# A change to a kernel

A Trainium2 kernel in raw Bass. Each change is traced through the code before it is run; then its result is given, and at the end why.

## The inputs

From the reference program:

~~~python
D_MODEL = 1024
BATCH = 1
SEQ = 512
DEPTH = 1
MLA_HEADS = 8
MLA_NOPE = 64
MLA_ROPE = 32
MLA_V = 64
MLA_QK = MLA_NOPE + MLA_ROPE
MLA_Q_RANK = 384
MLA_KV_RANK = 256
ROPE_THETA = 10000.0
NSA_HEADS = 8
NSA_KV_HEADS = 2
NSA_GROUP = NSA_HEADS // NSA_KV_HEADS
NSA_HEAD_DIM = 64
N_BRANCH = 3
CMP_BLOCK = 32
CMP_STRIDE = 16
CMP_HIDDEN = 128
SEL_BLOCK = 64
SEL_TOP_N = 16
WINDOW = 512
FORCE_SCORE = 1e4
REL_BUCKETS = 32
REL_MAX_DIST = 128
D_FF = 4 * D_MODEL
Q_BLOCK = 128
SEL_Q_BLOCK = 64
EPS = 1e-6
MLA_OUT = MLA_HEADS * MLA_V
NSA_OUT = NSA_HEADS * NSA_HEAD_DIM
MIX_WIDTH = MLA_OUT + NSA_OUT
IN_SPLIT_SIZES = (MLA_Q_RANK, MLA_KV_RANK, MLA_ROPE, NSA_HEADS * NSA_HEAD_DIM,
                  2 * N_BRANCH * NSA_KV_HEADS * NSA_HEAD_DIM, N_BRANCH * NSA_HEADS)
D_IN = sum(IN_SPLIT_SIZES)
kernel_name = "hymba_mla_nsa_hybrid_block"
_drawn_inputs = setup_inputs
def setup_inputs(seed: int = 0) -> dict:
    key = jax.random.key(seed)
    ks = jax.random.split(key, 21)
    L = DEPTH
    def nrm(k, shape, scale):
        return jax.random.normal(k, shape, jnp.float32) * scale
    def gain(k, shape):
        return 1.0 + 0.01 * jax.random.normal(k, shape, jnp.float32)
    return {
        "x": nrm(ks[0], (BATCH, SEQ, D_MODEL), 1.0),
        "ln1_g": gain(ks[1], (L, D_MODEL)),
        "w_in": nrm(ks[2], (L, D_MODEL, D_IN), D_MODEL ** -0.5),
        "mla_cq_norm_g": gain(ks[3], (L, MLA_Q_RANK)),
        "mla_ckv_norm_g": gain(ks[4], (L, MLA_KV_RANK)),
        "mla_w_uq": nrm(ks[5], (L, MLA_Q_RANK, MLA_HEADS * MLA_QK), MLA_Q_RANK ** -0.5),
        "mla_w_ukv": nrm(ks[6], (L, MLA_KV_RANK, MLA_HEADS * (MLA_NOPE + MLA_V)), MLA_KV_RANK ** -0.5),
        "mla_q_gain": gain(ks[7], (L, MLA_QK)),
        "mla_k_gain": gain(ks[8], (L, MLA_QK)),
        "nsa_q_gain": gain(ks[9], (L, NSA_HEAD_DIM)),
        "nsa_k_gain": gain(ks[10], (L, N_BRANCH, NSA_HEAD_DIM)),
        "nsa_cmp_pe": nrm(ks[11], (L, 2, CMP_BLOCK, NSA_HEAD_DIM), 0.1),
        "nsa_cmp_w1": nrm(ks[12], (L, 2, CMP_BLOCK * NSA_HEAD_DIM, CMP_HIDDEN), (CMP_BLOCK * NSA_HEAD_DIM) ** -0.5),
        "nsa_cmp_w2": nrm(ks[13], (L, 2, CMP_HIDDEN, NSA_HEAD_DIM), CMP_HIDDEN ** -0.5),
        "rel_bias": nrm(ks[14], (REL_BUCKETS, NSA_HEADS), 0.5),
        "grp_norm_mla": gain(ks[15], (L, MLA_OUT)),
        "grp_norm_nsa": gain(ks[16], (L, NSA_OUT)),
        "w_o": nrm(ks[17], (L, MIX_WIDTH, D_MODEL), MIX_WIDTH ** -0.5),
        "ln2_g": gain(ks[18], (L, D_MODEL)),
        "w_up": nrm(ks[19], (L, D_MODEL, D_FF), D_MODEL ** -0.5),
        "w_down": nrm(ks[20], (L, D_FF, D_MODEL), D_FF ** -0.5),
    }
def setup_inputs(seed=0):
    import zlib
    import numpy as np
    out = dict(_drawn_inputs(seed))
    spreads = {}
    factors = {'ln1_g': 4.749,
     'mla_cq_norm_g': 8.0,
     'mla_ckv_norm_g': 7.623,
     'mla_q_gain': 8.0,
     'mla_k_gain': 8.0,
     'nsa_q_gain': 8.0,
     'nsa_k_gain': 8.0,
     'grp_norm_mla': 8.0,
     'grp_norm_nsa': 8.0,
     'ln2_g': 7.643}
    for name, (base, spread) in spreads.items():
        noise = np.random.default_rng([zlib.crc32(name.encode()), seed]).standard_normal(out[name].shape)
        drawn = base * np.exp(spread * noise) if base else spread * noise
        out[name] = __import__('jax').numpy.asarray(drawn.astype(out[name].dtype))
    for name, factor in factors.items():
        out[name] = (out[name] * factor).astype(out[name].dtype)
    return out
~~~

## The kernel

This version passes the check below. Parts that the changes do not touch are left out, as marked.

~~~python
from contextlib import ExitStack
import concourse.bass as bass
import numpy as np
from concourse import mybir
F32 = mybir.dt.float32
F32R = mybir.dt.float32r
ALU = mybir.AluOpType
ACT = mybir.ActivationFunctionType
AX = mybir.AxisListType
P = 128
D_MODEL, SEQ, D_FF = 1024, 512, 4096
NT = SEQ // P
KD = D_MODEL // P
HEADS = 8
NOPE, ROPE, QK, VD = 64, 32, 96, 64
Q_RANK, KV_RANK = 384, 256
# ... lines 17 to 21 left out
EPS = 1e-6
# ... lines 23 to 35 left out
def weight_pieces():
# ... lines 37 to 47 left out
    add("wo", 3, 1024)
    add("w1", 4, 1024, False)
    add("wo", 8, 1024, first=3)
# ... lines 51 to 55 left out
PIECES = weight_pieces()
PIECE_AT = {(what, i): n for n, (what, i, _, _) in enumerate(PIECES)}
X_AGAIN = PIECE_AT["w1", 3]
APART = PIECE_AT[("up", 0), 0]
# ... lines 60 to 70 left out
    def mark(self, key=0):
        self.count += self.step
        self.known[self.name, key] = self.count
        return self.sem, self.step
    def at(self, key=0):
        return self.sem, self.known.get((self.name, key), self.step)
UNITS = [("mla", t, h) for t in range(NT) for h in range(HEADS)]
N_MLA = len(UNITS)
PAIRED = (0, 4, 1, 5, 2, 6, 3, 7)
for _b, _t, _hs in (("sel", 3, PAIRED), ("win", 3, PAIRED), ("sel", 2, PAIRED),
                    ("win", 2, PAIRED[:4]), ("cmp", 3, [0]), ("win", 2, PAIRED[4:]),
                    ("sel", 1, range(4)), ("cmp", 2, [0]), ("sel", 1, range(4, HEADS)),
                    ("win", 1, range(4)), ("cmp", 1, [0]), ("win", 1, range(4, HEADS)),
                    ("sel", 0, range(HEADS)), ("win", 0, range(5)), ("cmp", 0, [0]), ("win", 0, range(5, HEADS))):
    UNITS += [(_b, _t, h) for h in _hs]
OUTS = list(dict.fromkeys(u[0:2] for u in UNITS))
# ... lines 87 to 89 left out
BRANCHES = {t: sorted(("sel", "win", "cmp"), key=lambda b: max(n for n, u in enumerate(UNITS) if u[0:2] == (b, t))) for t in range(NT)}
PARTS = [o for o in OUTS if o[0] in ("win", "cmp")]
# ... lines 92 to 100 left out
WO_SPLIT = {0: 17 - N_MLA, 1: 27 - N_MLA, 2: 9, 3: 26, 4: 31, 5: 33, 6: 35, 7: 40}
# ... lines 102 to 112 left out
PAIR_QUERIES = {26: 3, N_MLA + 11: 2, N_MLA + 23: 1, N_MLA + 34: 0}
# ... lines 114 to 117 left out
DENSE += [("wo", *job) for job in WO_JOBS]
# ... lines 119 to 121 left out
def last_user(piece):
# ... lines 123 to 125 left out
    if what == "wo":
        return ("wo", i // 4, WO_LAST[i // 4], i // 2 % 2)
# ... lines 128 to 137 left out
for _m, _n in enumerate(SPLITS[RING:]):
# ... lines 139 to 142 left out
    if _what == "wo":
        SPLIT_AT_UNIT.setdefault(N_MLA + WO_SPLIT[PIECES[_n][1]], []).append(_n)
    elif _g == ("wo", 0, NT - 1, 1):
        SPLIT_AT_UNIT.setdefault(N_MLA + 51, []).append(_n)
    elif _g == ("nkv", NT - 1):
        SPLIT_AT_UNIT.setdefault(1 + unit_of(ROWS.index(_g), PIECES[SPLITS[_m]][1]), []).append(_n)
    else:
        SPLIT_AFTER.setdefault(_g, []).append(_n)
SPLIT_AT_UNIT.setdefault(N_MLA + 46, []).append(APART)
MIX_AT = {9: 0, 15: 1, 20: 2, 23: 3}
KC_AT, VC_AT, KT_AT = 19, 27, 25
TAIL = 3 * P
TAIL_READ = {KC_AT: "kc0", VC_AT: ("vd", 3), KT_AT: "k_cmp"}
def out_of(n):
    return OUTS.index(UNITS[n][0:2])
def paired(m):
    return OUTS[m][0] != "cmp" and OUTS[m][1] >= 2
def copied_by_act(n):
    return n % 2 == 0 or 2 * HEADS <= n < N_MLA and n % 4 == 3
FIRST_OF = [min(n for n in range(len(UNITS)) if out_of(n) == m) for m in range(len(OUTS))]
LAST_OF = [max(n for n in range(len(UNITS)) if out_of(n) == m) for m in range(len(OUTS))]
LAST_PAIRED = {LAST_OF[m]: m for m in range(len(OUTS)) if paired(m)}
# ... lines 165 to 172 stand in the diff
    if _kind != "cmp":
        _bank = 1 - _bank
BANK_BEFORE = [max((k for k in range(m) if OUT_BANK[k] == OUT_BANK[m]), default=None) for m in range(len(OUTS))]
MIX_SQUARE, MIX_TURN, MIX_HI, MIX_LO = ({N_MLA + 29 + d: 3, N_MLA + 37 + d: 2, N_MLA + e: 1}
                                        for d, e in ((7, 57), (10, 60), (11, 61), (12, 62)))
CONST_AT, _at = {}, 0
for _name, _n in (("ident", P), ("mask", SEQ), ("rope", NT * 64), ("g_q", QK), ("g_k", QK), ("g_nq", HD), ("g_nk", 3 * HD),
                  ("pe", 2 * CMP_BLOCK // 2), ("w2", 2 * HD), ("g_grp", D_MODEL // P), ("rel", HEADS)):
    if _name == "rel":
        CONST_LOADED = _at
    CONST_AT[_name] = (_at, _n)
    _at += _n
CONST_COLS = _at
def build(nc, a, out, known):
    with ExitStack() as ctx:
        base = (nc.sbuf_base + 63) // 64 * 64
        top = [base]
        def place(name, cols, dt=F32, at=None, parts=P):
            off = top[0] if at is None else at
            if at is None:
                top[0] += cols * 4
            assert off + cols * 4 <= nc.sbuf_usable_end, (name, off)
            return nc.alloc_sbuf_tensor_at(name, [parts, cols], dt, offset=off)[:, :]
        def psum(name):
            return ctx.enter_context(nc.psum_tensor(name, [P, 512], F32))[:, :]
        def signal(name, step=1):
            return Signal(nc, ctx, name, known, step)
        x_pad = place("x", NT * (D_MODEL + 4)).rearrange("p (t d) -> p t d", t=NT)
        x, x_eps, x_square = x_pad[:, :, 0:D_MODEL], x_pad[:, :, D_MODEL:D_MODEL + 1], x_pad[:, :, 0:D_MODEL + 1]
# ... lines 202 to 221 left out
        pt_buf = place("pt_buf", 2 * 512).rearrange("p (b n) -> p b n", b=2)
# ... lines 223 to 236 left out
        gain_row = place("gain_row", D_MODEL, at=r_mla, parts=1)
        c_row = place("c_row", NT * (Q_RANK + KV_RANK), at=r_mla + 4096).rearrange("p (t n) -> p t n", t=NT)
        r_mk = r_mla + NT * HEADS * P * 4
        gain_c = place("gain_c", Q_RANK + KV_RANK, at=r_mk)
        onehot = place("onehot", VEC, at=r_mk + 2560, parts=33)
        bias_vec = place("bias_vec", VEC, at=r_mk + 2560 + VEC * 4, parts=8)
        c_hi = place("c_hi", 5 * SEQ, F32R, at=r_bias).rearrange("p (k s) -> p k s", k=5)
        c_lo = place("c_lo", 5 * SEQ, F32R, at=r_bias + 5 * SEQ * 4).rearrange("p (k s) -> p k s", k=5)
        ln_row = place("ln_row", 2 * D_MODEL, at=r_work).rearrange("p (b n) -> p b n", b=2)
        ln_sq = place("ln_sq", D_MODEL + 1, at=r_work + 8192)
        ln2_row = place("ln2_row", 2 * D_MODEL, at=r_mk).rearrange("p (b n) -> p b n", b=2)
        ln2_sq = place("ln2_sq", D_MODEL + 1, at=r_mk + 8192)
        qk_row = place("qk_row", 2 * HEADS * QK, at=base).rearrange("p (b n) -> p b n", b=2)
# ... lines 250 to 256 stand in the diff
        hid_v = place("hid_v", 2 * NC, at=r_mk + 14848).rearrange("p (g c) -> p g c", g=2)
        k_cmp = place("k_cmp", 2 * NC, at=r_mk + 15360)
        hid_k = place("hid_k", 2 * NC, at=r_mk + 15616)
        kc_row = place("kc_row", HD, at=r_mk + 15872, parts=64)
        kc_sq = place("kc_sq", HD, at=r_mk + 16128, parts=64)
        r_mv = r_mk + 16384
        gain_ln2 = place("gain_ln2", D_MODEL, at=r_nk)
        q_pairs = [place(f"q_pairs{i}", HEADS * P, F32R, at=r).rearrange("p (h s) -> p h s", h=HEADS)
                   for i, r in enumerate((r_mv + 4096, r_mla + 8192))]
        mix_row = place("mix_row", 2 * 512, at=r_mla + 12288).rearrange("p (b n) -> p b n", b=2)
        gate_t = place("gate_t", SEQ, at=r_bias_c, parts=24)
# ... lines 268 to 273 stand in the diff
        a_lo = place("a_lo", UP_HALF * SEQ, F32R, at=r_mla + UP_HALF * SEQ * 4).rearrange("p (f s) -> p f s", f=UP_HALF)
        relu_b = place("relu_b", 2 * 512, at=r_work).rearrange("p (b n) -> p b n", b=2)
        sq_b = place("sq_b", 2 * 512, at=r_work + 4096).rearrange("p (b n) -> p b n", b=2)
        apart_hi = place("apart_hi", 1024, F32R, at=r_mla)
        apart_lo = place("apart_lo", 1024, F32R, at=r_mla + 4096)
        def halves_of(n):
            if n == APART:
                return apart_hi, apart_lo
            m = SPLIT_AT[n] % RING
            return w_hi[:, m, :], w_lo[:, m, :]
        def const(name, parts=P):
            at, n = CONST_AT[name]
            return consts[0:parts, at:at + n]
        def group_gains(n):
# ... lines 288 to 293 left out
        def stat(n):
            stat_at[0] += n
            assert stat_at[0] <= 384
            return stats[:, stat_at[0] - n:stat_at[0]]
        ss_ln, rs_ln = stat(NT), stat(NT)
        ss_c, rs_c, ss_kr = stat(2 * NT), stat(2 * NT), stat(NT)
        ss_row, rs_row = stat(16), stat(16)
        neg_max = stat(8 * 2)
        den, rden = stat(8 * 4), stat(8 * 4)
        half_neg = stat(8)
        ss_mix, rs_mix = stat(2 * NT), stat(2 * NT)
        pe_col, pe_lo, kc_ss, kc_rs = stat(2), stat(2), stat(1), stat(1)
        ones = stat(P)[0:1, :]
        banks = [psum(f"bank{i}") for i in range(8)]
# ... lines 308 to 314 stand in the diff
        onehot_in, vec_out = signal("onehot_in", 16), signal("vec_out", 16)
        bias_in, biasc_in = signal("bias_in", 16), signal("biasc_in", 16)
        gain2_in, y_out = signal("gain2_in", 16), signal("y_out", 16)
        hi_done, lo_done = signal("hi_done"), signal("lo_done")
        piece_used, taps_used = signal("piece_used"), signal("taps_used")
        dense_done, turned = signal("dense_done"), signal("turned")
        scores, mixed = signal("scores"), signal("mixed")
        pair_hi, pair_lo = signal("pair_hi"), signal("pair_lo")
        squares, copied, turn_hi = signal("squares"), signal("copied"), signal("turn_hi")
        probs, relu_done, a_hi_done = signal("probs"), signal("relu_done"), signal("a_hi_done")
        act_pt, exp_small = signal("act_pt"), signal("exp_small")
        ot_copied = signal("ot_copied")
        summed, scaled, turn_lo = signal("summed"), signal("scaled"), signal("turn_lo")
        lows, dve_pt, o_used = signal("lows"), signal("dve_pt"), signal("o_used")
        mixed_last = signal("mixed_last")
        dve_step, x2_done, sq_done, a_lo_done = signal("dve_step"), signal("x2_done"), signal("sq_done"), signal("a_lo_done")
        y_done = signal("y_done")
        rsqrt_done, pool_step, roped = signal("rsqrt_done"), signal("pool_step"), signal("roped")
        mix_done = signal("mix_done")
# ... lines 334 to 336 left out
        def raw_free(n):
# ... lines 338 to 340 left out
            return turned.at(("hid", i // 2)) if i % 2 else taps_used.at(n)
        def used_by(n):
            what, i, _, _ = PIECES[n]
            last = {"uq": Q_RANK // P, "ukv": KV_RANK // P, "wo": 2}.get(what, 4)
            if what[0] == "up":
                return dense_done.at((*what, i))
            if what[0] == "down":
                return mixed.at((*what, NT - 1)) if i == UP_HALF // 2 - 1 else piece_used.at(n)
            if i % last < last - 1:
                return piece_used.at(n)
            return dense_done.at(last_user(n))
        def up_bank(half, f):
            return ((S + O) if half == 0 else (D + T))[f % 4]
        def latent_bank(t):
# ... lines 355 to 370 stand in the diff
            return tiles[:, :, ::-1]
        block = ctx.enter_context(nc.Block())
        @block.sync
        def _(sp):
            def load_x(t):
                sp.dma_start(x[:, t, :], a["x"][t * P:(t + 1) * P, :]).then_inc(*x_in[t].mark())
            sp.dma_start(gain_row, a["gain_ln1"]).then_inc(*gain1_in.mark())
            for n, (what, i, width, split) in enumerate(PIECES):
                if n < NT:
                    load_x(n)
                if n >= RAW:
                    sp.wait_ge(*raw_free(n - RAW))
# ... lines 383 to 390 stand in the diff
                    sp.dma_start(consts[:, P:CONST_LOADED], a["consts"][:, P:]).then_inc(*consts_in.mark())
            for t in range(NT):
                for c in range(2):
                    sp.wait_ge(*y_done.at((t, c)))
                    sp.dma_start(out[t * P:(t + 1) * P, c * 512:(c + 1) * 512],
                                 x[:, t, c * 512:(c + 1) * 512]).then_inc(*y_out.mark((t, c)))
            sp.wait_ge(*y_out.at((NT - 1, 1)))
        @block.gpsimd
        def _(pool):
            pool.memset(half_neg, -0.5).then_inc(*pool_step.mark("half"))
            pool.memset(x_eps, (D_MODEL * EPS) ** 0.5).then_inc(*pool_step.mark("eps"))
            pool.memset(consts[0:33, CONST_AT["rel"][0]:CONST_AT["rel"][0] + 8], MASKED).then_inc(*pool_step.mark("rel0"))
            pool.wait_ge(*pool_step.at("rel0"))
            pool.dma_start(const("rel", 32), a["rel_bias"]).then_inc(*onehot_in.mark("rel"))
            def rsqrt(key, out_, in_, width, after=None):
                pool.tensor_scalar(in_, in_, 1.0 / width, EPS, ALU.mult, ALU.add).then_inc(*pool_step.mark(("ms", key)))
                pool.wait_ge(*pool_step.at(("ms", key)))
                n = in_.shape[1]
                pool.tensor_tensor(out_, in_, half_neg[0:in_.shape[0], 0:n], ALU.pow).then_inc(*rsqrt_done.mark(key))
            pool.wait_ge(*pool_step.at("half"))
# ... lines 411 to 415 left out
            pool.tensor_scalar(const("g_q"), const("g_q"), -float(QK) ** -0.5, 1.0, ALU.mult, ALU.mult).then_inc(*pool_step.mark("gq"))
            pool.tensor_scalar(const("g_nq"), const("g_nq"), -float(HD) ** -0.5, 1.0, ALU.mult, ALU.mult).then_inc(*pool_step.mark("gnq"))
            pool.wait_ge(*pool_step.at("gq"))
            for name, tab in (("g_q", tab_q), ("g_k", tab_k)):
# ... lines 420 to 427 left out
                ins.then_inc(*pool_step.mark(name))
# ... lines 429 to 432 left out
            for t in range(NT):
                ins = pool.tensor_scalar(ss_kr[:, t:t + 1], ss_kr[:, t:t + 1], QK * EPS, 1.0, ALU.add, ALU.mult)
            ins.then_inc(*pool_step.mark("kr"))
# ... lines 436 to 440 left out
            def rotate(name, t):
# ... lines 442 to 445 left out
                i = QK_ROWS.index((name, t))
# ... lines 447 to 452 left out
                ins.then_inc(*pool_step.mark(("rot", name, t)))
                pool.wait_ge(*pool_step.at(("rot", name, t)))
# ... lines 455 to 471 left out
            pool.wait_ge(*mixed.at(N_MLA - 1))
# ... lines 473 to 475 left out
            pool.memset(k_cmp, 0.0).then_inc(*pool_step.mark("zeros"))
            for h in range(HEADS):
                pool.dma_start(bias_ct[32 * (h % 4):32 * (h % 4) + 32, h // 4, :],
                               bass.AP(vec_dram.tensor, h * VEC + NEAR, [[CMP_STRIDE, NC], [1, SEQ]])
                               ).then_inc(*biasc_in.mark(h))
            def mix_row_of(g, t):
                pool.wait_ge(*squares.at(("mix", g, t)))
                at = g * NT + t
                rsqrt(("mix", g, t), rs_mix[:, at:at + 1], ss_mix[:, at:at + 1], 512)
                i = MIXES.index((g, t))
                if (g, t) == (1, 0):
                    return
                if i >= 2:
                    pool.wait_ge(*turned.at(("mix", *MIXES[i - 2])))
# ... lines 490 to 497 stand in the diff
                mix_row_of(0, t)
            pool.wait_ge(*dve_step.at("kc_ss"))
            rsqrt("kc", kc_rs[0:64, :], kc_ss[0:64, :], HD)
# ... lines 501 to 506 stand in the diff
            ln2_rsqrt(3)
            mix_row_of(1, 1)
            ln2_rsqrt(2)
            mix_row_of(1, 0)
            ln2_rsqrt(1)
            ln2_rsqrt(0)
        @block.scalar
        def _(act):
            act.dma_start(ident, a["consts"][:, 0:P]).then_inc(*ident_in.mark())
            def split_hi(n):
                width, hi = PIECES[n][2], halves_of(n)[0]
                act.wait_ge(*raw_in[n % RAW].at(n))
                if n == APART:
                    act.wait_ge(*mix_done.at((0, NT - 1)))
                elif SPLIT_AT[n] >= RING:
                    act.wait_ge(*used_by(SPLITS[SPLIT_AT[n] - RING]))
                if PIECES[n][0] == "wo":
# ... lines 524 to 538 left out
            def ln1_square(t):
                act.wait_ge(*x_in[t].at())
                if t == 0:
                    act.wait_ge(*pool_step.at("eps"))
                if t:
                    act.wait_ge(*squares.at(("ln1", t - 1)))
                act.activation(ln_sq, x_square[:, t, :], ACT.Square, scale=D_MODEL ** -0.5, accum_out=ss_ln[:, t:t + 1]).then_inc(*squares.mark(("ln1", t)))
# ... lines 546 to 636 left out
            def exp_unit(n):
                kind, t, h = UNITS[n]
                nk = 2 * P if kind == "cmp" else (t + 1) * P
                act.wait_ge(*lows.at(n))
                if n >= 2:
                    act.wait_ge(*turned.at(("p", n - 2)))
                if kind == "cmp":
                    act.activation(p_buf[:, n % 2, 0:nk], s_buf[:, n % 2, 0:nk], ACT.Exp, scale=-1.0).then_inc(*probs.mark(n))
                else:
                    m, d = (h + 8 * out_of(n)) % 16, h + 8 * (out_of(n) % 4)
                    act.activation(p_buf[:, n % 2, 0:nk], s_buf[:, n % 2, 0:nk], ACT.Exp, scale=-1.0,
                                   bias=neg_max[:, m:m + 1], accum_out=den[:, d:d + 1]).then_inc(*probs.mark(n))
            def pt_out(n):
                kind, t, h = UNITS[n]
                nk = 2 * P if kind == "cmp" else (t + 1) * P
# ... lines 652 to 657 stand in the diff
                bank = D[bank_of("D", ("cmp", t))]
                act.wait_ge(*scaled.at(("nkv", NT - 2 + t // 2)))
                act.activation(raw_cmp[:, t, :], bank[:, 0:256], ACT.Copy).then_inc(*copied.mark(("raw", t)))
                act.activation(gates[:, t, :], bank[:, 256:280], ACT.Exp, scale=-1.0).then_inc(*copied.mark(("cmp", t)))
            def norm_in(key):
                b, t = key
                i = NORMS.index(key)
                if i:
                    act.wait_ge(*summed.at(NORMS[i - 1]))
                if b == "nq":
                    act.activation(square.rearrange("p (r n) -> p r n", r=4), n_q[:, :, t * P:(t + 1) * P], ACT.Square).then_inc(*squares.mark(key))
                    return
                act.wait_ge(*dense_done.at(key))
                if t >= 2:
# ... lines 672 to 677 left out
            def ot_out(m):
                act.wait_ge(*mixed.at(LAST_OF[m]))
                act.activation(o_t_of(m), O[OUT_BANK[m]], ACT.Copy).then_inc(*ot_copied.mark(m))
            def pair_his(n):
# ... lines 682 to 690 left out
                if n in PAIR_QUERIES:
                    t = PAIR_QUERIES[n]
                    dst = q_pairs[t % 2]
                    if n >= N_MLA:
                        act.wait_ge(*(mixed.at(N_MLA - 1) if t == 2 else scores.at(UNITS.index(("win", t + 2, HEADS - 1)))))
# ... lines 696 to 699 left out
            def mla_step(n):
# ... lines 701 to 705 left out
                if n - 1 in ROW_END[NT:]:
                    compress_in(ROW_END.index(n - 1) - NT)
# ... lines 708 to 715 left out
            def mix_square(g, t):
                src = o_mla[:, t, :] if g == 0 else o_nsa[:, t % 2, :]
                i = MIXES.index((g, t))
# ... lines 719 to 721 left out
            def ln_square(t):
                act.wait_ge(*x2_done.at((1, t, 1)))
                if t == NT - 1:
                    act.wait_ge(*pool_step.at("eps again"))
                if t < NT - 1:
                    act.wait_ge(*squares.at(("ln2", t + 1)))
                act.activation(ln2_sq, x_square[:, t, :], ACT.Square, scale=D_MODEL ** -0.5, accum_out=ss_ln[:, t:t + 1]).then_inc(*squares.mark(("ln2", t)))
# ... lines 729 to 731 left out
            last = len(UNITS)
            for n in range(last + 6):
                if n - 3 >= 0 and n - 3 < last and copied_by_act(n - 3):
                    pt_out(n - 3)
                if n - 1 >= 0 and n - 1 < last:
                    exp_unit(n - 1)
                u = n - N_MLA
# ... lines 739 to 741 left out
                if n < N_MLA:
# ... lines 743 to 745 left out
                if u in (6, 8, 10, 12):
                    act.wait_ge(*o_used.at(("mla", u // 2 - 3)))
# ... lines 748 to 774 left out
            after(("wo", 1, 0, 0))
            ln_square(0)
            after(("wo", 1, 0, 1))
# ... lines 778 to 792 left out
        def _(dve):
            def split_lo(n):
                width, (hi, lo) = PIECES[n][2], halves_of(n)
                dve.wait_ge(*hi_done.at(n))
                if PIECES[n][0] == "wo":
# ... lines 798 to 874 left out
            def head_sums(name, t):
# ... lines 876 to 880 left out
                if (name, t) == ("ukv", 0):
                    dve.wait_ge(*pool_step.at("kr"))
                dve.wait_ge(*dve_step.at(("ss", name, t)))
                if name == "uq":
                    dve.tensor_scalar(ss, ss, 1.0 / QK, EPS, ALU.mult, ALU.add).then_inc(*summed.mark((name, t)))
                else:
                    dve.tensor_scalar(ss, ss, ss_kr[:, t:t + 1], 1.0 / QK, ALU.add, ALU.mult).then_inc(*summed.mark((name, t)))
            def head_rows(name, t):
# ... lines 889 to 903 left out
                if t == 0:
                    dve.wait_ge(*pool_step.at("g_q" if name == "uq" else "g_k"))
# ... lines 906 to 921 left out
            def low_unit(n):
                kind, t, h = UNITS[n]
# ... lines 924 to 928 left out
                if kind == "cmp":
                    s = s_buf[:, b, 0:256]
                    s3 = s.rearrange("p (h c) -> p h c", h=HEADS)
                    nm = neg_max[:, (8 * out_of(n)) % 16:(8 * out_of(n)) % 16 + 8]
# ... lines 933 to 935 left out
                    dve.tensor_reduce(nm, s3, AX.X, ALU.min).then_inc(*dve_step.mark(("c1", t)))
                    dve.wait_ge(*dve_step.at(("c1", t)))
                    dve.tensor_scalar(nm, nm, LEAST, None, ALU.min).then_inc(*dve_step.mark(("c2", t)))
                    dve.wait_ge(*dve_step.at(("c2", t)))
                    dve.tensor_tensor(s3, s3, nm.unsqueeze(2).to_broadcast([P, HEADS, NC]), ALU.subtract).then_inc(*lows.mark(n))
                    return
                m = (h + 8 * out_of(n)) % 16
                other = const("mask")[:, SEQ - nk:] if kind == "mla" else bias[:, h, SEQ - nk:]
                dve.tensor_tensor_reduce(s_buf[:, b, 0:nk], bank[:, 0:nk], other, 1.0, LEAST, ALU.add, ALU.min,
                                         neg_max[:, m:m + 1]).then_inc(*lows.mark(n))
            def pt_out(n):
                kind, t, h = UNITS[n]
                nk = 2 * P if kind == "cmp" else (t + 1) * P
# ... lines 949 to 954 stand in the diff
                bank = O[OUT_BANK[m]].rearrange("p (h n) -> p h n", h=HEADS)
                d, r = den[:, 8 * (m % 4):8 * (m % 4) + 8], rden[:, 8 * (m % 4):8 * (m % 4) + 8]
                n = max(i for i, u in enumerate(UNITS) if u[0] == kind and u[1] == t)
                dve.wait_ge(*probs.at(n))
                if kind == "cmp":
                    dve.wait_ge(*dve_step.at(("den", t)))
                dve.tensor_scalar(d, d, 1e-30, None, ALU.max).then_inc(*dve_step.mark(("d1", kind, t)))
                dve.wait_ge(*dve_step.at(("d1", kind, t)))
                dve.reciprocal(r, d).then_inc(*dve_step.mark(("d2", kind, t)))
                dve.wait_ge(*dve_step.at(("d2", kind, t)))
                if kind != "mla":
                    j = ("cmp", "sel", "win").index(kind)
                    dve.tensor_tensor(r, r, gates[:, t, 8 * j:8 * j + 8], ALU.mult).then_inc(*dve_step.mark(("d3", kind, t)))
# ... lines 968 to 970 left out
                if paired(m) and kind != "mla":
# ... lines 972 to 974 left out
                dve.wait_ge(*(turned.at(("orow", kind, t)) if paired(m) else mixed.at(n)))
                if kind == "mla":
                    dve.tensor_tensor(heads(o_mla[:, t, :]), bank, rb, ALU.mult).then_inc(*o_used.mark((kind, t)))
                elif kind == "sel":
# ... lines 979 to 981 left out
                else:
                    i = PARTS.index((kind, t))
# ... lines 984 to 988 left out
                    dve.wait_ge(*o_used.at((BRANCHES[t][BRANCHES[t].index(kind) - 1], t)))
                    dve.tensor_tensor(o_nsa[:, t % 2, :], o_nsa[:, t % 2, :], tmp, ALU.add).then_inc(*o_used.mark((kind, t)))
            def nsa_sum(key):
                j = NORMS.index(key) % 2
# ... lines 993 to 996 left out
            def nsa_row(key):
                b, t = key
                i = NORMS.index(key)
# ... lines 1000 to 1002 left out
                row = (nq_row if b == "nq" else raw_row[:, t % 2, 0:n * HD]).rearrange("p (h n) -> p h n", h=n)
                dve.wait_ge(*rsqrt_done.at(key))
                if b == "nq":
                    heads = lambda r: r.rearrange("p r (u n) -> p r u n", u=2)
                    dve.tensor_tensor(heads(nq_row.rearrange("p (r n) -> p r n", r=4)), heads(n_q[:, :, t * P:(t + 1) * P]),
# ... lines 1008 to 1059 left out
            dve.wait_ge(*pool_step.at("gnq"))
            def mla_step(n):
# ... lines 1062 to 1069 left out
                if n - 1 in ROW_END[NT:]:
                    gate_row(ROW_END.index(n - 1) - NT)
# ... lines 1072 to 1083 left out
            def compress(u):
# ... lines 1085 to 1112 left out
                if u in (14, 18):
                    kv = (u - 14) // 4
                    dve.wait_ge(*turned.at(("hid", kv)))
                    sums = TD[bank_of("T", ("hid", kv))][:, 0:4 * NC].rearrange("p (half g c) -> p half g c", half=2, g=2)
# ... lines 1117 to 1129 left out
                if u in (16, 21):
# ... lines 1131 to 1137 left out
                    if kv == 0:
                        dve.wait_ge(*pool_step.at("zeros"))
# ... lines 1140 to 1142 left out
                if u - 2 in MIX_AT:
                    mix_lows(0, MIX_AT[u - 2])
            def first_copies(u):
                if u == 4:
                    dve.wait_ge(*turned.at("gt"))
                    dve.tensor_copy(gate_t.rearrange("p (t s) -> p t s", t=NT),
                                    backwards(TD[bank_of("T", "gt")][0:24, :].rearrange("p (t s) -> p t s", t=NT))).then_inc(*dve_step.mark("gt"))
                if u == 6:
                    dve.wait_ge(*turned.at("gates"))
                    dve.tensor_copy(gates, TD[bank_of("T", "gates")][:, 0:NT * 24].rearrange("p (t n) -> p t n", t=NT)).then_inc(*dve_step.mark("gates"))
                if u in (8, 9):
                    g = u - 8
                    dve.wait_ge(*turned.at(("bc", g)))
                    dve.tensor_copy(bias_c[:, :, g, :], TD[bank_of("T", ("bc", g))].rearrange("p (t n) -> p t n", t=NT)).then_inc(*dve_step.mark(("bc", g)))
# ... lines 1157 to 1163 stand in the diff
                dve.tensor_tensor(xs, D[bank_of("D", ("wo", g, t, c))], xs, ALU.add).then_inc(*x2_done.mark((g, t, c)))
            last = len(UNITS)
            for n in range(last + 9):
                first_copies(n - N_MLA)
                if n - 3 >= 0 and n - 3 < last and not copied_by_act(n - 3):
                    pt_out(n - 3)
                if n == N_MLA:
                    dve.wait_ge(*bias_in.at())
                if n - 2 >= N_MLA and n - 2 < last and UNITS[n - 2][0] == "cmp":
                    t, m = UNITS[n - 2][1], out_of(n - 2)
                    dve.wait_ge(*probs.at(n - 2))
                    dve.tensor_reduce(den[:, 8 * (m % 4):8 * (m % 4) + 8], p_buf[:, (n - 2) % 2, 0:256].rearrange("p (h c) -> p h c", h=HEADS),
                                      AX.X, ALU.add).then_inc(*dve_step.mark(("den", t)))
                if n < last:
                    low_unit(n)
                compress(n - N_MLA)
                pair_los(n)
                if n < N_MLA:
                    mla_step(n)
                for m, at in enumerate(LAST_OF):
                    if n == at + (7 if paired(m) else 5 if at >= N_MLA else 6):
                        out_row(*OUTS[m])
                for m in SPLIT_AT_UNIT.get(n - 1, ()):
                    split_lo(m)
                for g, t, c, j in WO_AT.get(n - N_MLA, ()):
# ... lines 1189 to 1192 left out
                for t in (3, 2):
                    if n - N_MLA == LN2_AT[t][1]:
                        dve.wait_ge(*gain2_in.at())
                        ln2_rows(t)
                    if n - N_MLA == LN2_AT[t][2]:
# ... lines 1198 to 1205 left out
            after(("wo", 1, 0, 0))
            residual(1, 0, 1)
            ln2_rows(0)
            after(("wo", 1, 0, 1))
            ln_lows(0, "ln2")
            for half in range(2):
# ... lines 1212 to 1219 left out
                for c in range(2):
                    for i in range(UP_HALF // 2):
                        after(("down", half, c, i))
                    for t in range(NT):
                        dve.wait_ge(*mixed.at(("down", half, c, t)))
# ... lines 1225 to 1230 left out
        def _(pe):
# ... lines 1232 to 1246 left out
            def piece(what, i):
                n = PIECE_AT[what, i]
                pe.wait_ge(*lo_done.at(n))
                return halves_of(n)
            def used(ins, what, i):
                ins.then_inc(*piece_used.mark(PIECE_AT[what, i]))
# ... lines 1253 to 1260 left out
            def turn_ln(name, t, kind="T"):
                rows_ = ln_row if name == "ln1" else ln2_row
                for half in range(2):
                    if name == "ln1":
                        pe.wait_ge(*scaled.at((name, t, half)))
                    elif half == 0:
# ... lines 1267 to 1302 left out
            def latent_part(name, i, t):
# ... lines 1304 to 1315 left out
                elif t == NT - 1:
# ... lines 1317 to 1365 left out
            def query_part(i, t):
# ... lines 1367 to 1375 left out
                elif t == NT - 1:
# ... lines 1377 to 1399 left out
            def score_unit(n):
                kind, t, h = UNITS[n]
                nk = (t + 1) * P
                bank = S[n % 2]
                if n >= 2:
                    pe.wait_ge(*(dve_step.at(("c0", UNITS[n - 2][1])) if UNITS[n - 2][0] == "cmp" else lows.at(n - 2)))
                if n - 2 - N_MLA in TAIL_READ:
                    pe.wait_ge(*dve_step.at(TAIL_READ[n - 2 - N_MLA]))
                compress_tail(n - N_MLA)
                if n < 2:
                    pe.wait_ge(*copied.at(("nq", n)))
                if kind == "mla":
# ... lines 1412 to 1414 left out
                elif kind == "cmp":
# ... lines 1416 to 1418 left out
                else:
# ... lines 1420 to 1422 left out
                    at = 4 + 2 * int(kind == "win") + h // 4
# ... lines 1424 to 1426 left out
            def turn_unit(n):
                kind, t, h = UNITS[n]
# ... lines 1429 to 1431 left out
            def mix_unit(n):
                kind, t, h = UNITS[n]
                m = out_of(n)
# ... lines 1435 to 1438 left out
                if m >= 2 and (h == 0 or kind == "cmp"):
                    k2, t2 = OUTS[BANK_BEFORE[m]]
                    pe.wait_ge(*(o_used.at((k2, t2)) if k2 in ("mla", "sel") else dve_step.at(("o", k2, t2))))
# ... lines 1442 to 1444 left out
                else:
                    for j in range(t + 1):
                        v = m_v[:, j, h * VD:(h + 1) * VD] if kind == "mla" else \
                            n_v[:, j, int(kind == "win"), HD * (h // 4):HD * (h // 4) + HD]
                        ins = pe.matmul(bank[:, 64 * h:64 * h + 64], pt_of(n)[:, j * P:(j + 1) * P], v, start=j == 0, stop=j == t)
                ins.then_inc(*mixed.mark(n))
            def mix_pair(n):
                kind, t, _ = UNITS[n]
                m = out_of(n)
                at = P * (POSITION[n] // 2)
                for i in range(2):
                    pe.wait_ge(*(act_pt if copied_by_act(n + i) else dve_pt).at(n + i))
                if n == FIRST_OF[m]:
                    k2, t2 = OUTS[BANK_BEFORE[m]]
                    pe.wait_ge(*(o_used.at((k2, t2)) if k2 in ("mla", "sel") else dve_step.at(("o", k2, t2))))
                for j in range(t + 1):
                    for i in range(2):
                        h = UNITS[n + i][2]
# ... lines 1463 to 1469 stand in the diff
                    ins = pe.transpose(O[OUT_BANK[m]][:, c * P:(c + 1) * P], o_t_of(m)[:, c * P:(c + 1) * P], ident)
                ins.then_inc(*turned.mark(("orow", *OUTS[m])))
            def turn_nsa(key):
                b, t = key
                pe.wait_ge(*scaled.at(key))
                turn(key, [o_nsa[:, NORMS.index(key) % 2, k * P:(k + 1) * P] for k in range(4 if b == "nq" else 2)], (dve_step, ("turned", key)))
            def turn_taps(t):
                turn(("taps", t), [raw_cmp[:, t, j * P:(j + 1) * P] for j in range(2)], (dve_step, ("taps", t, 1)), kind="D")
            def hidden(kv, quarter):
                if quarter == 0:
                    take("D", ("hid", kv), (dve_step, ("z", kv)))
                    known["bank", "T", ("hid", kv)] = 2 + known["bank", "D", ("hid", kv)]
                bank = TD[known["bank", "T", ("hid", kv)]]
                n = PIECE_AT["w1", 2 * kv + quarter // 2]
# ... lines 1484 to 1493 left out
                if quarter == 3:
                    ins.then_inc(*turned.mark(("hid", kv)))
            def turn_mix(g, t):
                pe.wait_ge(*(mixed_last.at() if (g, t) == (1, 0) else mix_done.at((g, t))))
                turn(("mix", g, t), [mix_row[:, MIXES.index((g, t)) % 2, k * P:(k + 1) * P] for k in range(4)],
# ... lines 1499 to 1520 left out
            def project_out(g, t, c, j):
                key = ("wo", g, t, c)
# ... lines 1523 to 1527 left out
                h, l = piece("wo", i)
# ... lines 1529 to 1534 left out
                elif t == WO_LAST[g]:
                    used(ins, "wo", i)
# ... lines 1537 to 1545 left out
            last = len(UNITS)
            for n in range(last + 10):
                if n == N_MLA:
                    pe.wait_ge(*dve_step.at(("turned", NORMS[-1])))
                if n < last:
                    if UNITS[n] == ("cmp", NT - 1, 0):
                        pe.wait_ge(*dve_step.at("k_cmp"))
                    score_unit(n)
                if n < N_MLA:
                    for r, key in enumerate(ROWS):
                        here = [i for i in range(4) if unit_of(r, i) == n]
                        if here:
                            project(*key, here)
                if n in TURN_AT:
                    turn_heads(*TURN_AT[n])
                compress(n - N_MLA)
# ... lines 1562 to 1569 stand in the diff
                    turn_out(LAST_PAIRED[n - 6])
                if n - 4 in NORM_AT:
                    turn_nsa(NORM_AT[n - 4])
                if n in MIX_TURN:
                    turn_mix(1, MIX_TURN[n])
                if n == last + 8:
                    turn_mix(1, 0)
                for job in WO_AT.get(n - N_MLA, ()):
                    project_out(*job)
                for t in (3, 2):
                    if n - N_MLA == LN2_AT[t][2]:
                        turn_ln("ln2", t, kind="D")
                if n == last + 6:
                    pe.wait_ge(*turn_lo.at(("ln2", 2, 1)))
# ... lines 1584 to 1598 left out
            for half in range(2):
                for f in range(0 if half else STARTED, UP_HALF):
                    if f >= 4:
                        pe.wait_ge(*relu_done.at((half, f - 4)))
                    elif half:
                        pe.wait_ge(*x2_done.at(("part", 0, f)))
                    up(half, f, slice(0, SEQ)).then_inc(*dense_done.mark(("up", half, f)))
                for c in range(2):
                    for i in range(UP_HALF // 2):
                        h, l = piece(("down", half, c), i)
                        for t in range(NT):
# ... lines 1610 to 1621 left out
                            if i == UP_HALF // 2 - 1:
                                ins.then_inc(*mixed.mark(("down", half, c, t)))
                            elif t == NT - 1:
# ... lines 1625 to 1644 left out
    return np.eye(P, dtype=np.float32), mask, rope.reshape(P, -1), onehot
def kernel(**inputs):
# ... lines 1647 to 1653 left out
    for n, (what, i, width, _) in enumerate(PIECES):
# ... lines 1655 to 1657 left out
        elif what in ("uq", "ukv"):
            part = v["mla_w_" + what][0][i * P:(i + 1) * P]
        elif what == "w1":
            part = chunks(v["nsa_cmp_w1"][0, i // 2, 8 * P * (i % 2):8 * P * (i % 2 + 1)])
        elif what == "wo":
            k, c = 4 * (i // 4) + 2 * (i % 2), i // 2 % 2
            part = chunks(w_o[k * P:(k + 2) * P, 512 * c:512 * (c + 1)])
        elif what[0] == "up":
# ... lines 1666 to 1685 left out
    for _ in range(2):
        nc = bacc.Bacc("TRN2", target_bir_lowering=False, num_devices=1)
        ins = {k: nc.dram_tensor(k, x.shape, mybir.dt.from_np(x.dtype), kind="ExternalInput").ap() for k, x in arrays.items()}
        out = nc.dram_tensor("y", (SEQ, D_MODEL), F32, kind="ExternalOutput").ap()
        build(nc, ins, out, known)
    r = run_bass_kernel_spmd(nc, [arrays], core_ids=[0])
    return np.asarray(r.results[0]["y"]).reshape(1, SEQ, D_MODEL)
~~~

## The check

Each version is built for the chip and then run in the instruction-level simulator with its race detector on. The run must end, and the outputs must be finite and agree with the reference within bounds. A version can fail by a data race, a semaphore race, a deadlock, NaN or inf, wrong values, a read of memory that it has not written, or a refusal by the build. The simulator fills memory that was never written with NaN and refuses most reads of bytes that still belong to an earlier tile. The race detector takes semaphore waits and drains, with what follows from them, as order. Queue order serves between TensorE's matmuls and transposes, except in the row-tile case below; on another engine it does not order a compute instruction's write after an earlier compute instruction's read, whatever the distance. It also counts as data races, when nothing orders them, two engines on one PSUM bank and 32-partition quadrant, reads included; two matmuls from different row tiles of one tiling mode into one bank and quadrant; and two Pool instructions in which different Q7 cores both read or both write the same 16 partitions, the cores being counted from each operand's start partition. A wait on an engine's compute instruction covers its earlier compute instructions. Most reads of SBUF or PSUM bytes last written under another tensor's name are refused, padding included.

## Change 1, to the kernel above

~~~diff
--- before.py
+++ after.py
@@ -165,8 +165,15 @@
 POSITION = [sum(out_of(k) == out_of(n) for k in range(n)) for n in range(len(UNITS))]
 def second_of_pair(n):
     return POSITION[n] % 2 == 1
+def last_of_four(n):
+    return POSITION[n] % 4 == 3
+def four_of(n):
+    last = [k for k in range(n + 1) if out_of(k) == out_of(n)][-4:]
+    return last[0], last[2]
 def product_unit(n):
-    return n if not paired(out_of(n)) or second_of_pair(n) else n + 1
+    if not paired(out_of(n)):
+        return n
+    return next(k for k in range(n, len(UNITS)) if out_of(k) == out_of(n) and last_of_four(k))
 OUT_BANK, _bank = [], 1
 for _kind, _ in OUTS:
     OUT_BANK.append(1 - _bank)
@@ -250,7 +257,7 @@
         qk_out = place("qk_out", HEADS * QK, at=base + 6144)
         qk_sq = place("qk_sq", HEADS * QK, at=base + 9216)
         rope_t = place("rope_t", HEADS * ROPE, at=base + 12288)
-        nq_row = place("nq_row", 512, at=base + 13312)
+        nq_row = place("nq_row", 512, at=base + 14336)
         tap_planes = place("tap_planes", 4 * TAP, at=r_mk).rearrange("p (j s) -> p j s", j=4)
         bias_ct = place("bias_ct", 2 * SEQ, at=r_mk + 4 * TAP * 4).rearrange("p (g s) -> p g s", g=2)
         v_diag = place("v_diag", 2 * 256, at=r_mk + 12800).rearrange("p (g n) -> p g n", g=2)
@@ -268,6 +275,9 @@
         o_t = place("o_t", 512, at=r_mask)
         pt_far = place("pt_far", 2 * 512, at=base).rearrange("p (b n) -> p b n", b=2)
         o_t_far = place("o_t_far", 512, at=base + 4096)
+        pt_more = place("pt_more", 4 * 512, at=base + 6144).rearrange("p (b n) -> p b n", b=4)
+        pt_x = place("pt_x", 4 * 512, at=base + 2 * 4112).rearrange("p (b n) -> p b n", b=4)
+        pt_mk = place("pt_mk", 4 * 512, at=r_mk).rearrange("p (b n) -> p b n", b=4)
         pt_mv = place("pt_mv", 2 * 512, at=r_mv).rearrange("p (b n) -> p b n", b=2)
         z_buf = place("z_buf", 3 * 2 * 2 * N_CMP, at=r_mask + SEQ * 4).rearrange("p (a b n) -> p a b n", a=3, b=2)
         a_hi = place("a_hi", UP_HALF * SEQ, F32R, at=r_mla).rearrange("p (f s) -> p f s", f=UP_HALF)
@@ -308,7 +318,7 @@
         D, T, S, O = banks[0:2], banks[2:4], banks[4:6], banks[6:8]
         TD = T + D
         x_in = [signal(f"x_in{t}", 16) for t in range(NT)]
-        x_back = signal("x_back", 16)
+        x_back, x_rest = signal("x_back", 16), signal("x_rest", 16)
         raw_in = [signal(f"raw_in{s}", 16) for s in range(RAW)]
         ident_in = signal("ident_in", 16)
         consts_in, gain1_in, gainc_in = signal("consts_in", 16), signal("gain1_in", 16), signal("gainc_in", 16)
@@ -355,16 +365,25 @@
             return (S + O)[t]
         def down_banks(half, c):
             return (D + T) if (half + c) % 2 == 0 else (S + O)
+        def pt_home(n):
+            if n < 2 * HEADS:
+                return "buf", n % 2
+            places = 8 if paired(out_of(n)) else 4
+            i = n % places
+            if i < 2:
+                return "buf", i
+            if i < 4:
+                return ("mv" if n >= N_MLA else "far"), i - 2
+            return ("more" if n < N_MLA else "x" if n < N_MLA + 2 * HEADS else "mk"), i - 4
+        pt_homes = [pt_home(n) for n in range(len(UNITS))]
         def pt_of(n):
-            if n < 2 * HEADS or n % 4 < 2:
-                return pt_buf[:, n % 2, :]
-            return (pt_mv if n >= N_MLA else pt_far)[:, n % 4 - 2, :]
+            home, i = pt_homes[n]
+            return {"buf": pt_buf, "far": pt_far, "mv": pt_mv, "more": pt_more, "x": pt_x, "mk": pt_mk}[home][:, i, :]
         def pt_last(n):
-            if n < 2 * HEADS + 2:
-                return n - 2 if n >= 2 else None
-            if n < 2 * HEADS + 4:
-                return None
-            return N_MLA - 1 if n in (N_MLA + 2, N_MLA + 3) else product_unit(n - 4)
+            if pt_homes[n][0] in ("mv", "x") and not any(h == pt_homes[n] for h in pt_homes[:n]):
+                return N_MLA - 1
+            same = [k for k in range(n) if pt_homes[k] == pt_homes[n]]
+            return product_unit(same[-1]) if same else None
         def o_t_of(m):
             return o_t_far if OUTS[m][0] == "mla" else o_t
         def backwards(tiles):
@@ -383,8 +402,12 @@
                 sp.dma_start(raw[:, n % RAW, 0:width], a["weights"][n, :, 0:width]).then_inc(*raw_in[n % RAW].mark(n))
                 if n == X_AGAIN:
                     sp.wait_ge(*turned.at(("orow", "mla", NT - 1)))
-                    for t in range(NT):
+                    for t in range(2):
                         sp.dma_start(x[:, t, :], a["x"][t * P:(t + 1) * P, :]).then_inc(*x_back.mark(t))
+                if n == PIECE_AT["wo", 5]:
+                    sp.wait_ge(*mixed.at(LAST_OF[OUTS.index(("win", 3))]))
+                    for t in range(2, NT):
+                        sp.dma_start(x[:, t, :], a["x"][t * P:(t + 1) * P, :]).then_inc(*x_rest.mark(t))
                 if n == 3:
                     sp.dma_start(gain_c, a["gain_c"]).then_inc(*gainc_in.mark())
                 if n == 4:
@@ -490,8 +513,6 @@
                 pool.wait_ge(*rsqrt_done.at(("mix", g, t)))
                 src = o_mla[:, t, :] if g == 0 else o_nsa[:, t % 2, :]
                 pool.tensor_scalar(mix_row[:, i % 2, :], src, rs_mix[:, at:at + 1], 1.0, ALU.mult, ALU.mult).then_inc(*mix_done.mark((g, t)))
-            pool.wait_ge(*turned.at(("orow", "mla", NT - 1)))
-            pool.memset(x_eps, (D_MODEL * EPS) ** 0.5).then_inc(*pool_step.mark("eps again"))
             pool.wait_ge(*pair_lo.at(("k", NT - 1)))
             pool.dma_start(gain_ln2, a["gain_ln2"]).then_inc(*gain2_in.mark())
             for t in range(3):
@@ -501,6 +522,7 @@
             mix_row_of(0, 3)
             for t in (3, 2):
                 mix_row_of(1, t)
+            pool.memset(x_eps, (D_MODEL * EPS) ** 0.5).then_inc(*pool_step.mark("eps again"))
             def ln2_rsqrt(t):
                 pool.wait_ge(*squares.at(("ln2", t)))
                 pool.tensor_tensor(rs_ln[:, t:t + 1], ss_ln[:, t:t + 1], half_neg[:, 0:1], ALU.pow).then_inc(*rsqrt_done.mark(("ln2", t)))
@@ -652,6 +674,8 @@
                 act.wait_ge(*turned.at(("p", n)))
                 if pt_last(n) is not None:
                     act.wait_ge(*mixed.at(pt_last(n)))
+                elif pt_homes[n][0] == "mk":
+                    act.wait_ge(*turned.at(("hid", 1)))
                 act.activation(pt_of(n)[:, 0:nk], TD[bank_of("T", ("p", n))][:, 0:nk], ACT.Copy).then_inc(*act_pt.mark(n))
             def compress_in(t):
                 act.wait_ge(*dense_done.at(("cmp", t)))
@@ -949,6 +973,8 @@
                 dve.wait_ge(*turned.at(("p", n)))
                 if pt_last(n) is not None:
                     dve.wait_ge(*mixed.at(pt_last(n)))
+                elif pt_homes[n][0] == "mk":
+                    dve.wait_ge(*turned.at(("hid", 1)))
                 dve.tensor_copy(pt_of(n)[:, 0:nk], TD[bank_of("T", ("p", n))][:, 0:nk]).then_inc(*dve_pt.mark(n))
             def out_row(kind, t):
                 m = OUTS.index((kind, t))
@@ -1157,7 +1183,9 @@
             def residual(g, t, c):
                 dve.wait_ge(*dense_done.at(("wo", g, t, c)))
                 if (g, t, c) == (0, 0, 0):
-                    dve.wait_ge(*x_back.at(NT - 1))
+                    dve.wait_ge(*x_back.at(1))
+                if (g, t, c) == (0, 2, 0):
+                    dve.wait_ge(*x_rest.at(NT - 1))
                 if g:
                     dve.wait_ge(*x2_done.at((0, t, c)))
                 xs = x[:, t, 512 * c:512 * c + 512]
@@ -1463,7 +1491,8 @@
                         v = m_v[:, j, h * VD:(h + 1) * VD] if kind == "mla" else \
                             n_v[:, j, int(kind == "win"), HD * (h // 4):HD * (h // 4) + HD]
                         ins = pe.matmul(O[OUT_BANK[m]][64 * i:64 * i + 64, at:at + P], v, pt_of(n + i)[:, j * P:(j + 1) * P], start=j == 0, stop=j == t)
-                ins.then_inc(*mixed.mark(n + 1))
+                if last_of_four(n + 1):
+                    ins.then_inc(*mixed.mark(n + 1))
             def turn_out(m):
                 pe.wait_ge(*ot_copied.at(m))
                 for c in range(4):
@@ -1562,8 +1591,9 @@
                 if n - 4 >= 0 and n - 4 < last:
                     if not paired(out_of(n - 4)):
                         mix_unit(n - 4)
-                    elif second_of_pair(n - 4):
-                        mix_pair(n - 5)
+                    elif last_of_four(n - 4):
+                        for k in four_of(n - 4):
+                            mix_pair(k)
                 if n - 2 >= 0 and n - 2 < last:
                     turn_unit(n - 2)
                 if n - 6 in LAST_PAIRED:
~~~

### Trace

1. Hunks in order.
 - New `last_of_four` and `four_of`; `product_unit` now gives the end of a four.
 - `nq_row` moves from base+13312 to base+14336.
 - New `pt_more` (base+6144), `pt_x` (base+8224) and `pt_mk` (r_mk), 8192 B each.
 - New semaphore `x_rest`.
 - `pt_home`, `pt_of`, `pt_last` rewritten.
 - The x reload splits: rows 0-1 at `X_AGAIN`, rows 2-3 after piece ("wo", 5).
 - The pool's "eps again" memset moves behind `mix_row_of(1, 2)`.
 - Both `pt_out` get a wait on `turned ("hid", 1)`.
 - `residual` waits on `x_back.at(1)` and `x_rest.at(3)`.
 - `mixed` is marked once per four, and PE issues two `mix_pair` per four.

2. Units. mla is 0-31, sel3 32-39, win3 40-47, sel2 48-55, win2 56-59 and 61-64, cmp3 60, sel1 from 65, with 100 in all. Paired outputs are mla2 (16-23), mla3 (24-31), sel3, win3, sel2 and win2. Fours end at 19, 23, 27, 31, 35, 39, 43, 47, 51, 55, 59, 64. `four_of(19)` = (16, 18); `four_of(64)` = (61, 63), since cmp3 has another output. `mix_pair(61)` then takes 61, 62 and `mix_pair(63)` takes 63, 64. No pair straddles unit 60.

3. Does any wait name an unmarked `mixed` key? `Signal.at` would fall back to 1, which is too early. Printed uses with a unit's key are `N_MLA - 1` = 31, `LAST_OF[m]`, `pt_last` through `product_unit`, and `mixed.at(n)` in `out_row`, which is chosen only when not `paired(m)`. Position 7 satisfies `POSITION[n] % 4 == 3`, so every such key is marked.

4. Slots by hand. Units 16, 17 use buf 0, 1 after 14, 15. Units 18, 19 use far and 20-23 use more 0-3. Unit 24 takes buf 0 after unit 16, waiting on mixed(19), which PE issues at n=23; the copy comes at n=27. Units 34, 35 (mv) and 36-39 (x) wait on mixed(31). Unit 44 waits on mixed(39), issued at n=43. Units 52-55 use mk. Unit 60 (four places) takes buf 0 after 56, waiting on mixed(59): PE n=63 mixes 59 before `turn_unit(61)`, and that mix needs copies 56-59, of which 56 and 58 precede 60's copy on ACT's queue and 57 and 59 are DVE's. Unit 61 takes mk 1 after 53 (mixed 55), 64 takes buf 0 after 60, 65 buf 1 after 57, 66 mv 0 after 58, and 68 buf 0 after 64 (mixed 64, PE n=68). Every awaited product precedes its waiter's need, so no cycle arises here.

5. PSUM. Each pair opens and closes its own groups, with halves i=0, 1 on partitions 0-63 and 64-127 and columns `at = P * (POSITION[n] // 2)`. The Trainium skill's PSUM page says a start clears bits per bank and quadrant, not data. The second pair's start in the same quadrants comes after the first pair's last j, so nothing still accumulating is lost. The bank wait `if n == FIRST_OF[m]` still sits on the first pair.

6. `pt_x` covers base+8224 to 16416: row 2, its eps column, and nearly all of row 3. Its old contents are `pt_more`, last read by mixed(31), and `nq_row`. `nq_row` ends at 16384, inside row 3's data. Its values pass on to the norm turns, and PE holds unit 32 behind `dve_step ("turned", NORMS[-1])`; the `turned` wait of unit 36 carries that on. First-use order closes.

7. Reload. Rows 0-1 end at 8208, below 8224, so they miss `pt_x`. They cover `pt_far`, `o_t_far` and part of `pt_more`, all read before `turned ("orow", "mla", 3)`. Rows 2-3 wait on `mixed.at(47)`, which covers every `pt_x` read, and through the pt signals every `pt_x` write. `x_back.at(1)` and `x_rest.at(3)` are each 32, the full total for two DMAs. The DMA page warns that a partial count on a shared semaphore proves nothing; these are full counts.

8. Can SP hang? x_rest is queued after the ("wo", 5) load, which waits on the piece RAW earlier. The pieces run wo 0-2, w1 0-3, wo 3-5. With RAW 3 or 4 that piece is w1 3 or w1 2, freed by about u=18, where DVE already waits on hid 1. With RAW 2 it would be wo 3, split near u=27, perhaps behind `residual(0, 2, 0)` on DVE, and a cycle could form. RAW and the residual slots are left out. mixed(47) is issued at u=19 and wo 6 is split only at u=35, so stalling SP starves no weight split before then.

9. "eps again". `pt_x` overwrites row 2's eps column at base+12320. The pool memset follows `mix_row_of(1, 3)`, which waits on squares of a row that includes win3, hence on PE after mixed(47). The ACT reader waits `pool_step.at("eps again")` in `ln_square(3)`. Could the pool wait on ACT behind that? `mix_square(1, 2)` stands at u=39, while `x2_done (1, 3, 1)` needs wo 7, split from u=40. So ACT passes the square first. No cycle.

10. `pt_mk` covers r_mk to +8192. `tap_planes` holds 4*TAP*4 bytes, followed by `bias_ct` (4096) and `v_diag` at +12800; abutting placement gives TAP 544, so 8704 B, and `pt_mk` lies inside `tap_planes`. Its PE reads end with `turned ("hid", 1)`, awaited on first uses 52-55. Later, `ln2_row` reuses the bytes: DVE's `ln2_rows(3)` needs ACT squares behind `x2_done (1, 3, 1)`, whose PE matmuls follow the u=40 split of wo 7, after mixed(64) at u=36. Ordered.

11. `pt_more` first use, units 20-23, has no wait beyond `turned ("p", n)`. It covers `qk_out`, `qk_sq` and `rope_t` (base+6144 to 13312); `nq_row` now starts at exactly 14336, where it ends. Are the head rows finished? `pt_far`, already over `qk_row`, is written from unit 18 with no other wait, so the `qk_row` reads are ordered before p18. `qk_out` is read by PE in `turn_heads`; if that is queued before `turn_unit(20)` at n=22, the wait on p20 covers it, and `rope_t` and `qk_sq` users feed it. Score unit 24 at n=24 needs t=3 heads turned and copied, leaving little room later than that. `TURN_AT` is left out; this stays the chief doubt.

12. No printed line gives a fault. The riskiest new access is the copy into `pt_more` over `qk_out`; `turned.at(("p", n))` closes it if the last `turn_heads` precedes n=22. Next is SP's order around wo 5. The forecast is a pass; failing that, a race on `pt_more` or a hang at x_rest.

Verdict before the run: it passes the check (chance of passing: 71 in 100).

### Result

The version passed the check. It also gave the right result on a Trainium2 chip.

## Why change 1 passed

A near version failed with a data race:

~~~text
RaceCondition: Single-core race (core 0)
WRITE(nq_row_91) without proper synchronization with prior op WRITE(pt_x_108) which is Activation instruction #197, but this WRITE is only synchronized with Activation instructions through #196.
Prior Instruction I-1038 : ACT Activation wait:S[turned]>=65 out=[dt.float32@pt_x_108_set+1024:[[2048, 128], [1, 384]]] in=[dt.float32@bank3_set:[[512, 128], [1, 384]], 0, 1, 0] func=ActivationFunctionType.Copy  update:S[act_pt]++1
[cut]
~~~

From that version to this one (the hunks that bear on the fault; 3 others are left out):

~~~diff
--- before.py
+++ after.py
@@ -258,5 +258,5 @@
         qk_sq = place("qk_sq", HEADS * QK, at=base + 9216)
         rope_t = place("rope_t", HEADS * ROPE, at=base + 12288)
-        nq_row = place("nq_row", 512, at=base + 13312)
+        nq_row = place("nq_row", 512, at=base + 14336)
         tap_planes = place("tap_planes", 4 * TAP, at=r_mk).rearrange("p (j s) -> p j s", j=4)
         bias_ct = place("bias_ct", 2 * SEQ, at=r_mk + 4 * TAP * 4).rearrange("p (g s) -> p g s", g=2)
@@ -276,4 +276,5 @@
         pt_far = place("pt_far", 2 * 512, at=base).rearrange("p (b n) -> p b n", b=2)
         o_t_far = place("o_t_far", 512, at=base + 4096)
+        pt_more = place("pt_more", 4 * 512, at=base + 6144).rearrange("p (b n) -> p b n", b=4)
         pt_x = place("pt_x", 4 * 512, at=base + 2 * 4112).rearrange("p (b n) -> p b n", b=4)
         pt_mk = place("pt_mk", 4 * 512, at=r_mk).rearrange("p (b n) -> p b n", b=4)
@@ -374,11 +375,11 @@
             if i < 4:
                 return ("mv" if n >= N_MLA else "far"), i - 2
-            return ("mk" if n >= N_MLA + 2 * HEADS else "x"), i - 4
+            return ("more" if n < N_MLA else "x" if n < N_MLA + 2 * HEADS else "mk"), i - 4
         pt_homes = [pt_home(n) for n in range(len(UNITS))]
         def pt_of(n):
             home, i = pt_homes[n]
-            return {"buf": pt_buf, "far": pt_far, "mv": pt_mv, "x": pt_x, "mk": pt_mk}[home][:, i, :]
+            return {"buf": pt_buf, "far": pt_far, "mv": pt_mv, "more": pt_more, "x": pt_x, "mk": pt_mk}[home][:, i, :]
         def pt_last(n):
-            if pt_homes[n][0] == "mv" and not any(h == pt_homes[n] for h in pt_homes[:n]):
+            if pt_homes[n][0] in ("mv", "x") and not any(h == pt_homes[n] for h in pt_homes[:n]):
                 return N_MLA - 1
             same = [k for k in range(n) if pt_homes[k] == pt_homes[n]]
~~~

The weakest place is the new transposed-probability storage used while `nq_row` is still live. In the near version units 20-23 took `pt_x`. The message's write, at `pt_x_108_set+1024` with 384 columns, fits slot 2 of unit 22 (`mla`, t=2, an ACT copy): base+12320 to 13856. `nq_row` then began at base+13312, so 544 bytes overlapped. DVE's write of `nq_row` was ordered only after ACT #196, not #197. It is a plain write-after-write race named by the message.

Here `nq_row` sits at base+14336 to 16384, and mla units use `pt_more`, base+6144 to 14336, which stops exactly there. `pt_x` (base+8224 to 16416) does cover `nq_row`, but its first user is unit 36. PE waits on `dve_step.at(("turned", NORMS[-1]))` at `n == N_MLA` before any NSA unit, and unit 36's copy waits on `turned` of its own transpose, so the norm work is finished by then. The added `"x"` case in `pt_last` makes it wait on `mixed` of unit 31 too, which covers the old `pt_more` reads. The deciding rule, that a write needs a completion-ordered path after an earlier write of the same bytes by another engine, comes from the stated check and the message.

The trace in hindsight. The forecast was right. Steps 6 and 11 decided it: `pt_more` ends where `nq_row` starts, and `pt_x` over `nq_row` is held behind `NORMS[-1]`. Step 9 is false: "`mix_square(1, 2)` stands at u=39". `MIX_SQUARE` with d=7 gives tile 3 at 36 and tile 2 at 37+7 = 44; 39 is `MIX_TURN` for tile 3. As 44 lies after its u=40, "So ACT passes the square first" did not follow; the place of `ln_square(3)` is left out. The pass settles for the simulator that doubt, the `TURN_AT` doubt of step 11 and the RAW doubt of step 8. Step 10 guessed TAP, and step 11 leaned on left-out head-row lines.

To carry over. When a buffer is given more slots over reused SBUF, add up its byte range against every scratch row still written at that time, and find the wait that orders each overlapping pair before the first new user.
